# A change to a kernel

A Trainium2 kernel in raw Bass. Each change is traced through the code before it is run; then its result is given, and at the end why.

## The inputs

From the reference program:

~~~python
D_MODEL = 1024
BATCH = 1
SEQ = 256
DEPTH = 2
GRID_W = 64
CTX_LEN = 256
HEAD_DIM = 64
ROPE_THETA = 10000.0
NORM_EPS = 1e-6
Q_BLOCK = 128
ATTN_SCALE = HEAD_DIM ** -0.5
GDN_HEADS = 4
GDN_DK = 64
GDN_DV = 64
GDN_CONV = 5
GDN_CHUNK = 64
GDN_CONV_CH = 2 * GDN_HEADS * GDN_DK + GDN_HEADS * GDN_DV
MLA_HEADS = 4
MLA_Q_RANK = 256
MLA_KV_RANK = 128
MLA_NOPE = 64
MLA_ROPE = 32
MLA_V = 64
MLA_SCALE = (MLA_NOPE + MLA_ROPE) ** -0.5
SWA_HEADS = 4
SWA_KV_HEADS = 2
WINDOW = 128
GQA_HEADS = 4
GQA_KV_HEADS = 2
D_MIX = GDN_HEADS * GDN_DV + MLA_HEADS * MLA_V + SWA_HEADS * HEAD_DIM + GQA_HEADS * HEAD_DIM
IN_SPLITS = (
    GDN_HEADS * GDN_DK, GDN_HEADS * GDN_DK, GDN_HEADS * GDN_DV, GDN_HEADS * GDN_DV,
    2 * GDN_HEADS, 2 * GDN_HEADS,
    MLA_Q_RANK, MLA_KV_RANK, MLA_ROPE,
    SWA_HEADS * HEAD_DIM, SWA_KV_HEADS * HEAD_DIM, SWA_KV_HEADS * HEAD_DIM,
    GQA_HEADS * HEAD_DIM, GQA_KV_HEADS * HEAD_DIM, GQA_KV_HEADS * HEAD_DIM,
)
N_EXPERTS = 64
~~~

The reference program's inputs, by name, type and shape:

~~~text
x: float32 [1, 256, 1024]
c: float32 [1, 1024]
ctx: float32 [1, 256, 1024]
c_ctx: float32 [1024]
w_mod: float32 [2, 1024, 6144]
b_mod: float32 [2, 6144]
norm1_g: float32 [2, 1024]
norm2_g: float32 [2, 1024]
w_in: float32 [2, 1024, 2480]
gdn_conv_w: float32 [2, 5, 768]
gdn_a_log: float32 [2, 2, 4]
gdn_dt_bias: float32 [2, 2, 4]
gdn_norm_g: float32 [2, 64]
mla_qn_g: float32 [2, 256]
mla_kvn_g: float32 [2, 128]
mla_w_uq: float32 [2, 256, 384]
mla_w_ukv: float32 [2, 128, 512]
mla_qk_g: float32 [2, 2, 96]
swa_qk_g: float32 [2, 2, 64]
swa_sink: float32 [2, 4]
gqa_qk_g: float32 [2, 2, 64]
w_out: float32 [2, 1024, 1024]
router_w: float32 [2, 1024, 64]
router_bias: float32 [2, 64]
exp_w_gu: float32 [2, 64, 1024, 768]
exp_w_down: float32 [2, 64, 384, 1024]
shared_w_gu: float32 [2, 1024, 768]
shared_w_down: float32 [2, 384, 1024]
~~~

## The kernel

This version passes the check below. Parts that the changes do not touch are left out, as marked.

~~~python
from contextlib import ExitStack
import numpy as np
import concourse.bass as bass
from concourse import mybir
P = 128
D = 1024
KD = D // P
DEPTH = 2
CTX = 256
SEQ = 256
GRID_W = 64
HEADS = 4
HD = 64
THETA = 10000.0
EPS = 1e-6
D_IN = 2480
QKV = 768
REST = D_IN - QKV
NCHUNK = 4
CW = REST // NCHUNK
CONV = 5
MLA_QR, MLA_KVR, MLA_NOPE, MLA_ROPE, MLA_V = 256, 128, 64, 32, 64
MLA_D = MLA_NOPE + MLA_ROPE
WINDOW = 128
NE = 64
TOPK = 6
CODES = 8
DE = 384
KE = DE // P
ROUTED = 2.5
NT = 4
MIX = 1024
C_Z, C_A, C_B, C_MQ, C_MKV, C_MKR = 0, 256, 264, 272, 528, 656
C_SQ, C_SV, C_GQ, C_GV = 688, 1072, 1200, 1584
# ... lines 35 to 37 left out
ALU = mybir.AluOpType
ACT = mybir.ActivationFunctionType
AX = mybir.AxisListType.X
CONST = {}
# ... lines 42 to 48 left out
N_CONST = _at
NO_CODE = 1 << 20
def rope_table(rot, copies):
    rows = np.repeat(np.arange(SEQ // GRID_W), GRID_W)
    cols = np.tile(np.arange(GRID_W), SEQ // GRID_W)
    axis = rot // 2
    freq = THETA ** (-np.arange(0, axis, 2) / axis)
    sign = np.concatenate([-np.ones(axis // 2), np.ones(axis // 2)] * 2)
    ang = np.concatenate([rows[:, None] * freq] * 2 + [cols[:, None] * freq] * 2, axis=1)
    return np.tile(np.cos(ang), copies), np.tile(np.sin(ang) * sign, copies)
def constants():
    a = np.zeros((P, N_CONST), np.float32)
    i, j = np.arange(P)[:, None], np.arange(P)[None, :]
    def put(name, value):
        lo, hi = CONST[name]
        a[:, lo:hi] = value
# ... lines 65 to 71 left out
    for w in (32, 64, 128):
        put(f"m{w}", (i // w == j // w) & (i // (w // 2) != j // (w // 2)))
    q = np.arange(SEQ)[:, None]
    s = np.arange(SEQ)[None, :]
    far = np.where(np.abs(q - s) <= WINDOW, 0.0, -1e30)
    tiles = lambda t: t.reshape(2, P, -1).transpose(1, 0, 2).reshape(P, -1)
    put("window", tiles(far))
    cos, sin = rope_table(HD, 6)
    put("cos_hd", tiles(cos))
    put("sin_hd", tiles(sin))
    cos, sin = rope_table(MLA_ROPE, HEADS)
    put("cos_pe", tiles(cos))
    put("sin_pe", tiles(sin))
    put("experts", np.arange(NE)[None, :])
    return a
class Signal:
    def __init__(self, sem, steps, by=1):
        self.sem, self.by = sem, by
        self.base = [by * sum(steps[:u]) for u in range(len(steps))]
    def at(self, use, n):
        return self.base[use] + n * self.by
def build(nc, x, c, ctx, c_ctx, w_mod, b_mod, norm1_g, norm2_g, w_in, gdn_conv_w, gdn_a_log, gdn_dt_bias,
          gdn_norm_g, mla_qn_g, mla_kvn_g, mla_w_uq, mla_w_ukv, mla_qk_g, swa_qk_g, swa_sink, gqa_qk_g,
          w_out, router_w, router_bias, exp_w_gu, exp_w_down, shared_w_gu, shared_w_down, consts, out):
    with ExitStack() as stack:
        def sb(name, shape, dt=F32):
            return stack.enter_context(nc.sbuf_tensor(name, shape, dt))
        def dram(name, shape, dt=F32):
            return nc.dram_tensor(name, shape, dt, kind="Internal").ap()
        def sig(name, steps, by=1):
            return Signal(stack.enter_context(nc.semaphore(name)), steps, by)
        OUT_TILES = [[0, 1, 2, 3]] * (DEPTH - 1) + [[2, 3]]
        ALL = [0, 1, 2, 3]
        NOUT = [len(t) for t in OUT_TILES]
        ps = [stack.enter_context(nc.psum_tensor(f"bank{i}", [P, 512], F32)) for i in range(8)]
        xs = sb("xs", [P, NT, D])
        hreg = sb("hreg", [P, NT * D])
        htreg = sb("htreg", [P, NT * D])
        modreg = sb("modreg", [P, 6 * D])
        const = sb("const", [P, N_CONST])
        A_WORDS = 27648
        arena = sb("arena", [P, A_WORDS])
        stat = sb("stat", [P, 512])
        def carve(reg, at, *dims, part=P, dt=None):
            n = int(np.prod(dims))
            v = reg[0:part, at:at + n]
            if dt is not None:
                v = v.bitcast(dt)
            names = "abcd"[:len(dims)]
            if len(dims) == 1:
                return v
            return v.rearrange(f"p ({' '.join(names)}) -> p {' '.join(names)}",
                               **{k: d for k, d in zip(names[1:], dims[1:])})
        def K(name, *dims):
            lo, hi = CONST[name]
            return carve(const, lo, *(dims or (hi - lo,)))
        ident = K("ident")
        ones = K("ones")
        h = carve(hreg, 0, NT, D)
        mix = h
        acc = h
        hT = carve(htreg, 0, KD, NT * P)
        mod = carve(modreg, 0, 3, 2, D)
        wmod = [carve(arena, 4096 * b, KD, 512) for b in range(3)]
# ... lines 136 to 149 left out
        SM = {}
# ... lines 151 to 164 left out
        N_SMALL = len(small_src)
# ... lines 166 to 177 left out
        S = carve(arena, 6848 + 1024, HEADS, HD, part=HD)
# ... lines 179 to 226 left out
        NL = NE + 2
        lst = sb("lst", [P, NT, NL], U32)
        lsg = sb("lsg", [P, NT, NL], U32)
        gidx = sb("gidx", [P, 2, 1], U32)
        sidx = sb("sidx", [P, 2, 1], U32)
        hg = [carve(htreg, 1024 * b, D) for b in range(2)]
        hgT = [carve(htreg, 2048 + 1024 * b, KD, P) for b in range(2)]
        yo = [carve(modreg, 1024 * b, D) for b in range(2)]
# ... lines 235 to 239 left out
        h_d = dram("h_d", [NT * P, D])
        list_d = dram("list_d", [NT * P * NE, 1], U32)
        y_d = dram("y_d", [NT * P * CODES, D])
        LAYERS = range(DEPTH)
        one = [1] * DEPTH
        U = 2 * DEPTH
        n_norm = [NT if u % 2 == 0 else NOUT[u // 2] for u in range(U)]
        phase_done = sig("phase_done", [1])
        dve_step = stack.enter_context(nc.semaphore("dve_step"))
        act_step = stack.enter_context(nc.semaphore("act_step"))
        pool_go = stack.enter_context(nc.semaphore("pool_go"))
        pool_step = stack.enter_context(nc.semaphore("pool_step"))
# ... lines 252 to 264 left out
        h_ready = sig("h_ready", n_norm)
        hT_psum = sig("hT_psum", [2 * n for n in n_norm])
        hT_ready = sig("hT_ready", [2 * n for n in n_norm])
        small_loaded = sig("small_loaded", [N_SMALL + 6] * DEPTH, 16)
# ... lines 269 to 280 left out
        gate_act = sig("gate_act", [4] * DEPTH)
        qk_meansq = sig("qk_meansq", one)
        qk_std = sig("qk_std", one)
        qk_normed = sig("qk_normed", one)
        qkT_psum = sig("qkT_psum", [2 * NT] * DEPTH)
        qkT_ready = sig("qkT_ready", [2 * NT] * DEPTH)
        class Steps:
            def __init__(self, name, steps):
                self.steps = steps
                self.signal = sig(name, [len(steps) * NB] * DEPTH)
                self.sem = self.signal.sem
            def after(self, l, b, s):
                return self.signal.at(l, b * len(self.steps) + self.steps.index(s) + 1)
        NB = 2 * NT
        g_pe = Steps("gdn_pe", ["sums", "decay", "decayT", "kk", "kq", "aT", "n2", "n2T", "p1", "n4", "n4T", "p2", "n8",
                                "p3", "P32", "z32", "pz32", "P64", "z64", "pz64", "P128", "z128", "pz128", "ks",
                                "vn", "o", "s"])
        g_dve = Steps("gdn_dve", ["decay_in", "a", "n", "b", "qk", "pt0", "pt1", "pt2", "pt3", "pt32", "pt64", "pt128",
                                  "x", "vns", "out"])
        g_act = Steps("gdn_act", ["sums", "decay", "decayT", "n2", "n2T", "n4", "n4T", "n8", "P32", "z32", "P64", "z64",
                                  "P128", "z128", "vn"])
        state_zero = sig("state_zero", [2] * DEPTH)
# ... lines 303 to 315 left out
        hdT_ready = sig("hdT_ready", [6 * NT] * DEPTH)
        units = [[(m, hh, t) for m in ("mla", "swa", "gqa") for hh in range(HEADS) for t in OUT_TILES[l]] for l in LAYERS]
        NU = [len(u) for u in units]
        scores_psum = sig("scores_psum", NU)
# ... lines 320 to 345 left out
        sh_gu = sig("shared_gu_psum", NOUT)
        sh_silu = sig("shared_silu", NOUT)
        sh_act = sig("shared_act", NOUT)
        sh_aT_psum = sig("shared_actT_psum", NOUT)
        sh_aT = sig("shared_actT", NOUT)
        sh_dn = sig("shared_down_psum", NOUT)
        sh_y = sig("shared_y", [2 * n for n in NOUT])
        R = NOUT
        EX = {}
        for kind, steps, extra in (("first", [NE] * DEPTH, 1), ("more", [NE * (r - 1) for r in R], 0)):
            more = [s + extra for s in steps]
            half = [s // 2 for s in steps]
            EX[kind] = dict(
                w=[sig(f"{kind}_weights_loaded{b}", half, 32) for b in range(2)],
                g_idx=sig(f"{kind}_gather_idx", more), gathered=sig(f"{kind}_gathered", more, 16),
                hT_psum=sig(f"{kind}_slotT_psum", more), hT=sig(f"{kind}_slotT", more),
                gu=sig(f"{kind}_gu_psum", steps), silu=sig(f"{kind}_silu", steps), act=sig(f"{kind}_act", steps),
                aT_psum=sig(f"{kind}_actT_psum", steps), aT=sig(f"{kind}_actT", steps), dn=sig(f"{kind}_down_psum", steps),
                y=sig(f"{kind}_y", [2 * s for s in steps]), s_idx=sig(f"{kind}_scatter_idx", steps),
                scattered=[sig(f"{kind}_scattered{b}", half, 16) for b in range(2)])
        yrow_loaded = [sig(f"yrow_loaded{b}", [n // 2 for n in NOUT], 16) for b in range(2)]
        y_added = sig("y_added", NOUT)
        out_stored = sig("out_stored", [2], 16)
        phases = {}
        def phase_end(eng, name):
            n = phases[name] = phases.get(name, 0) + 1
            eng.drain().then_inc(phase_done.sem, 1)
            eng.wait_ge(phase_done.sem, 5 * n)
        def bc(ap, at, n):
            v = ap.unsqueeze(at)
            shape = list(v.shape)
            shape[at] = n
            return v.broadcast_to(shape)
        def heads4(ap, d=HD):
            if len(ap.shape) == 2:
                return ap.rearrange("p (g d) -> p g d", d=d)
            return ap.rearrange("p t (g d) -> p t g d", d=d)
        tok = lambda t: slice(t * P, (t + 1) * P)
        PHASES_OF_LAYER = ("norm 1, projection, DeltaNet's inputs, DeltaNet, latent projections, heads, attention, "
                           "output projection, norm 2, routing, experts, further slots, combination")
        def more_slots(eng, l, body, sems):
            big = eng.value_load(maxcnt[0:1, 0:1], min_val=0, max_val=NT * P)
            with eng.If(big > P):
                with eng.Fori(1, R[l]) as r:
                    with eng.Fori(0, NE // 2) as i:
                        for b in range(2):
                            body(EX["more"], l, r, 2 * i + b, r * NE + 2 * i + (b - NE), r * (NE // 2) + i - NE // 2, b)
            with eng.Else():
                for s, steps in sems:
                    eng.sem_inc(s.sem, steps * s.by)
            eng.nop()
        block = stack.enter_context(nc.Block())
        @block.sync
        def _(sp):
            sp.dma_start(const[:], consts).then_inc(start_loaded.sem, 16)
            sp.dma_start(xs[:, 0:2, :], ctx.rearrange("a (t p) d -> p (a t) d", p=P)).then_inc(start_loaded.sem, 16)
            sp.dma_start(xs[:, 2:4, :], x.rearrange("a (t p) d -> p (a t) d", p=P)).then_inc(start_loaded.sem, 16)
            with nc.allow_non_contiguous_dma(reason="conditioning vectors as columns"):
                sp.dma_start(ccol[:, 0, :], c_ctx.rearrange("(k p) -> p k", p=P)).then_inc(cond_loaded.sem, 16)
                sp.dma_start(ccol[:, 1, :], c.rearrange("a (k p) -> p (a k)", p=P)).then_inc(cond_loaded.sem, 16)
            for l in LAYERS:
                if l:
                    sp.wait_ge(modrow_stored.sem, modrow_stored.at(l - 1, 1))
# ... lines 409 to 422 left out
            def load_mod(l, half):
                for i in range(3):
                    for s in range(2):
                        j = 3 * half + i
                        sp.dma_start(mod[:, i, s, :], mod_d[l, s:s + 1, j * D:(j + 1) * D].broadcast_to([P, D])
                                     ).then_inc(mod_loaded.sem, 16)
            for l in LAYERS:
# ... lines 430 to 458 left out
                sp.dma_start(sdn, shared_w_down[l].rearrange("(k p) n -> p k n", p=P)).then_inc(shared_loaded.sem, 16)
                for i, t in enumerate(OUT_TILES[l]):
                    sp.wait_ge(h_ready.sem, h_ready.at(2 * l + 1, i + 1))
                    sp.dma_start(h_d[tok(i), :], h[:, t, :]).then_inc(h_stored.sem, 16)
                sp.wait_ge(h_stored.sem, h_stored.at(l, NOUT[l]))
                phase_end(sp, "sp")
# ... lines 465 to 470 left out
                def load_expert(X, e, b):
                    sp.dma_start(wgu[b], exp_w_gu[l, bass.ds(e, 1)].rearrange("e (k p) n -> p (e k) n", p=P)
                                 ).then_inc(X["w"][b].sem, 16)
                    sp.dma_start(wdn[b], exp_w_down[l, bass.ds(e, 1)].rearrange("e (k p) n -> p (e k) n", p=P)
                                 ).then_inc(X["w"][b].sem, 16)
                X = EX["first"]
                for b in range(2):
                    load_expert(X, b, b)
                with sp.Fori(1, NE // 2) as i:
                    for b in range(2):
                        sp.wait_ge(X["dn"].sem, X["dn"].at(l, 2 * i + (b - 1)))
                        load_expert(X, 2 * i + b, b)
                phase_end(sp, "sp")
                def load_more(X, l, r, e, n, m, b):
                    sp.wait_ge(X["dn"].sem, X["dn"].at(l, n))
                    load_expert(X, e, b)
                more_slots(sp, l, load_more, [(EX["more"]["w"][b], NE // 2 * (R[l] - 1)) for b in range(2)])
                phase_end(sp, "sp")
                for i in range(NOUT[l]):
                    if i >= 2:
                        sp.wait_ge(y_added.sem, y_added.at(l, i - 1))
                    sp.dma_start(yrow[i % 2], y_d.rearrange("(t p k) d -> t p k d", p=P, k=CODES)[i, :, 0:TOPK, :]
                                 ).then_inc(yrow_loaded[i % 2].sem, 16)
                phase_end(sp, "sp")
            for i in range(2):
                sp.dma_start(out[0, tok(i), :], xs[:, 2 + i, :]).then_inc(out_stored.sem, 16)
            sp.wait_ge(out_stored.sem, 32)
        @block.tensor
        def _(pe):
# ... lines 500 to 509 left out
            phase_end(pe, "pe")
            def norm(u, tiles):
                for i, t in enumerate(tiles):
                    pe.wait_ge(h_ready.sem, h_ready.at(u, i + 1))
                    for half in range(2):
                        n = 2 * i + half
                        if n >= 4:
                            pe.wait_ge(hT_ready.sem, hT_ready.at(u, n - 3))
                        for k in range(4):
                            last = pe.transpose(ps[n % 4][:, tok(k)], h[:, t, tok(4 * half + k)], ident)
                        last.then_inc(hT_psum.sem, 1)
            def up_norm(l):
                for t in range(NT):
# ... lines 523 to 541 left out
            for l in LAYERS:
# ... lines 543 to 586 left out
                    def done(ins):
                        ins.then_inc(g_pe.sem, 1)
                    def four(bank, lhs, rhs, w=P, rows=P, at=0):
                        for hh in range(HEADS):
                            last = mm(ps[bank][0:rows, at + hh * w:at + (hh + 1) * w], lhs(hh), rhs(hh), start=True, stop=True)
                        return last
# ... lines 593 to 656 left out
                def unit(u):
                    m, hh, t = units[l][u]
                    q_, k_ = {"mla": (mqT, mkT), "swa": (sqT, skT), "gqa": (gqT, gkT)}[m]
                    kh = hh if m == "mla" else hh // 2
                    nk = 4 if t >= 2 else 2
                    vcol = {"mla": None, "swa": C_SV, "gqa": C_GV}[m]
                    v = [mkv[:, s, hh * P + HD:(hh + 1) * P] if m == "mla" else pj[:, s, vcol + kh * HD:vcol + (kh + 1) * HD]
                         for s in range(nk)]
                    return q_[:, hh, tok(t)], k_[:, kh, 0:nk * P], v, nk
# ... lines 666 to 717 left out
                def shared_gu(i):
                    t = OUT_TILES[l][i]
                    if i >= 2:
                        pe.wait_ge(sh_act.sem, sh_act.at(l, i - 1))
                    for half in range(2):
                        for k in range(KD):
                            last = mm(ps[2 * (i % 2) + half][:, 0:DE], hT[:, k, tok(t)], sgu[:, k, DE * half:DE * (half + 1)],
                                      start=(k == 0), stop=(k == KD - 1))
                    last.then_inc(sh_gu.sem, 1)
# ... lines 727 to 753 left out
                def slots_transposed(X, n, b):
                    pe.wait_ge(X["gathered"].sem, X["gathered"].at(l, n + 1))
                    pe.wait_ge(X["hT"].sem, X["hT"].at(l, n))
                    for k in range(KD):
                        last = pe.transpose(ps[k // 4][:, tok(k % 4)], hg[b][:, tok(k)], ident)
                    last.then_inc(X["hT_psum"].sem, 1)
                def gate_up(X, n, m, b):
                    pe.wait_ge(X["w"][b].sem, X["w"][b].at(l, m + 1))
                    pe.wait_ge(X["hT"].sem, X["hT"].at(l, n + 1))
                    pe.wait_ge(X["act"].sem, X["act"].at(l, n))
                    for half in range(2):
                        for k in range(KD):
                            last = mm(ps[2 + half][:, 0:DE], hgT[b][:, k, :], wgu[b][:, k, DE * half:DE * (half + 1)],
                                      start=(k == 0), stop=(k == KD - 1))
                    last.then_inc(X["gu"].sem, 1)
                def down(X, n, b):
                    pe.wait_ge(X["act"].sem, X["act"].at(l, n + 1))
                    pe.wait_ge(X["aT"].sem, X["aT"].at(l, n))
                    for k in range(KE):
                        last = pe.transpose(ps[6][:, tok(k)], act_[:, tok(k)], ident)
                    last.then_inc(X["aT_psum"].sem, 1)
                    pe.wait_ge(X["aT"].sem, X["aT"].at(l, n + 1))
                    pe.wait_ge(X["y"].sem, X["y"].at(l, 2 * n))
                    for half in range(2):
                        for k in range(KE):
                            last = mm(ps[4 + half][:], actT[:, k, :], wdn[b][:, k, 512 * half:512 * half + 512],
                                      start=(k == 0), stop=(k == KE - 1))
                    last.then_inc(X["dn"].sem, 1)
                X = EX["first"]
                slots_transposed(X, 0, 0)
                with pe.Fori(0, NE // 2) as i:
                    for b in range(2):
                        n = 2 * i + b
                        gate_up(X, n, i, b)
                        slots_transposed(X, 2 * i + (b + 1), 1 - b)
                        down(X, n, b)
                phase_end(pe, "pe")
                def pe_more(X, l, r, e, n, m, b):
                    slots_transposed(X, n, b)
                    gate_up(X, n, m, b)
                    down(X, n, b)
                more_slots(pe, l, pe_more, [(EX["more"][s], NE * (R[l] - 1)) for s in ("hT_psum", "gu", "aT_psum", "dn")])
                phase_end(pe, "pe")
                phase_end(pe, "pe")
        @block.scalar
        def _(act):
            count = [0]
            def link(ins):
                count[0] += 1
                ins.then_inc(act_step, 1)
                act.wait_ge(act_step, count[0])
# ... lines 805 to 807 left out
            phase_end(act, "act")
            def norm(u, tiles):
                for i, t in enumerate(tiles):
                    fn(h[:, t, :], xs[:, t, :], ACT.Square, accum_out=stat[:, i:i + 1]).then_inc(squares_ready.sem, 1)
                act.wait_ge(meansq_ready.sem, meansq_ready.at(u, 1))
                fn(stat[:, 8:8 + len(tiles)], stat[:, 4:4 + len(tiles)], ACT.Sqrt).then_inc(std_ready.sem, 1)
                for i, t in enumerate(tiles):
                    for half in range(2):
                        act.wait_ge(hT_psum.sem, hT_psum.at(u, 2 * i + half + 1))
                        fn(hT[:, 4 * half:4 * half + 4, tok(t)], ps[(2 * i + half) % 4][:].rearrange("p (k n) -> p k n", k=4),
                           ACT.Copy).then_inc(hT_ready.sem, 1)
            for l in LAYERS:
                norm(2 * l, ALL)
                phase_end(act, "act")
                act.wait_ge(pads_ready.sem, pads_ready.at(l, 2))
# ... lines 823 to 850 left out
                    def copy(step, dst, bank, f=ACT.Copy, w=512):
                        act.wait_ge(g_pe.sem, g_pe.after(l, b, step))
                        fn(dst, ps[bank][:, 0:w], f).then_inc(g_act.sem, 1)
# ... lines 854 to 919 left out
                phase_end(act, "act")
                norm(2 * l + 1, OUT_TILES[l])
                phase_end(act, "act")
                act.wait_ge(router_psum.sem, router_psum.at(l, 1))
                fn(scores[:, 0:NOUT[l], :], ps[7][:, 0:NE * NOUT[l]].rearrange("p (t e) -> p t e", e=NE), ACT.Sigmoid
                   ).then_inc(sigmoid_ready.sem, 1)
                for i, t in enumerate(OUT_TILES[l]):
                    act.wait_ge(sh_gu.sem, sh_gu.at(l, i + 1))
                    if i:
# ... lines 929 to 934 left out
                phase_end(act, "act")
                def act_expert(X, l, r, e, n, m, b):
                    act.wait_ge(X["gu"].sem, X["gu"].at(l, n + 1))
                    act.wait_ge(X["act"].sem, X["act"].at(l, n))
                    fn(sgb, ps[2][:, 0:DE], ACT.Silu).then_inc(X["silu"].sem, 1)
                    act.wait_ge(X["aT_psum"].sem, X["aT_psum"].at(l, n + 1))
                    act.wait_ge(X["dn"].sem, X["dn"].at(l, n))
                    fn(actT, ps[6][:, 0:DE].rearrange("p (k n) -> p k n", k=KE), ACT.Copy).then_inc(X["aT"].sem, 1)
                    act.wait_ge(X["dn"].sem, X["dn"].at(l, n + 1))
                    act.wait_ge(X["scattered"][b].sem, X["scattered"][b].at(l, m))
                    fn(yo[b][:, 0:512], ps[4][:], ACT.Copy).then_inc(X["y"].sem, 1)
                with act.Fori(0, NE // 2) as i:
                    for b in range(2):
                        act_expert(EX["first"], l, 0, None, 2 * i + b, i, b)
                phase_end(act, "act")
                steps = NE * (R[l] - 1)
                more_slots(act, l, act_expert, [(EX["more"][s], steps) for s in ("silu", "aT", "y")])
                phase_end(act, "act")
                phase_end(act, "act")
        @block.vector
        def _(dve):
            count = [0]
            def link(ins):
                count[0] += 1
                ins.then_inc(dve_step, 1)
                dve.wait_ge(dve_step, count[0])
            tt, ts, stt, red = dve.tensor_tensor, dve.tensor_scalar, dve.scalar_tensor_tensor, dve.tensor_reduce
            for l in LAYERS:
                dve.wait_ge(modb_loaded.sem, modb_loaded.at(l, 6))
                for j in range(12):
# ... lines 965 to 974 left out
            phase_end(dve, "dve")
            def norm(u, tiles):
                n = len(tiles)
                dve.wait_ge(squares_ready.sem, squares_ready.at(u, n))
                ts(stat[:, 4:4 + n], stat[:, 0:n], 1.0 / D, EPS, ALU.mult, ALU.add).then_inc(meansq_ready.sem, 1)
                dve.wait_ge(std_ready.sem, std_ready.at(u, 1))
                link(dve.reciprocal(stat[:, 12:12 + n], stat[:, 8:8 + n]))
                dve.wait_ge(mod_loaded.sem, mod_loaded.at(u, 6))
                for i, t in enumerate(tiles):
                    s = t // 2
                    link(stt(h[:, t, :], xs[:, t, :], stat[:, 12 + i:13 + i], mod[:, 1, s, :], ALU.mult, ALU.mult))
                    tt(h[:, t, :], h[:, t, :], mod[:, 0, s, :], ALU.add).then_inc(h_ready.sem, 1)
            def group_meansq(dst, src, sq, d, eps=EPS, scale=None):
                link(tt(sq, src, src, ALU.mult))
                link(red(dst, sq, AX, ALU.add))
                return ts(dst, dst, 1.0 / d if scale is None else scale, eps, ALU.mult, ALU.add)
            for l in LAYERS:
# ... lines 992 to 1013 left out
                dve.wait_ge(gate_act.sem, gate_act.at(l, 2))
                ts(ge, ge, 1.0, None, ALU.add).then_inc(gate_in.sem, 1)
                dve.wait_ge(gate_act.sem, gate_act.at(l, 3))
                link(stt(gz, gz, 0.0, ge, ALU.max, ALU.add))
# ... lines 1018 to 1020 left out
                link(red(gsum, heads4(gsq), AX, ALU.add))
                ts(gsum, gsum, EPS, None, ALU.add).then_inc(qk_meansq.sem, 1)
                dve.wait_ge(qk_std.sem, qk_std.at(l, 1))
                link(dve.reciprocal(grs, grs))
# ... lines 1025 to 1028 left out
                for b in range(NB):
# ... lines 1030 to 1038 left out
                    def done(ins):
                        ins.then_inc(g_dve.sem, 1)
# ... lines 1041 to 1057 left out
                    done(tt(M_QK, M_QK, over_h(inc), ALU.mult))
                    dve.wait_ge(g_pe.sem, g_pe.after(l, b, "aT"))
                    link(stt(M_NT, bank(4), -1.0, over_h(K("b16")), ALU.mult, ALU.mult))
                    done(tt(M_PT, M_NT, over_h(ident), ALU.add))
# ... lines 1062 to 1134 left out
                def rope(v, cos, sin, n1, n2, d2):
                    a = carve(arena, 13040, n1, n2 * 2 * d2)
                    b = carve(arena, 13040 + 1024, n1, n2 * 2 * d2)
                    link(tt(a, v, cos, ALU.mult))
                    pair = lambda w: w.rearrange("p a (b q r) -> p a b q r", q=2, r=d2)
                    for q in range(2):
                        link(tt(pair(b)[:, :, :, q, :], pair(v)[:, :, :, 1 - q, :], pair(sin)[:, :, :, q, :], ALU.mult))
                    return tt(v, a, b, ALU.add)
# ... lines 1143 to 1153 left out
                for s in range(NU[l] + 2):
                    if s < NU[l]:
# ... lines 1156 to 1164 left out
                        if m == "swa":
                            link(stt(row[:, 0:1], row[:, 0:1], scale, srow("sink")[:, hh:hh + 1], ALU.mult, ALU.max))
                            scale = 1.0
                        ts(row[:, 1:2], row[:, 0:1], -scale, None, ALU.mult).then_inc(negmax_ready.sem, 1)
                    if s >= 2:
                        u = s - 2
# ... lines 1171 to 1202 left out
                for i in range(n_t):
# ... lines 1204 to 1206 left out
                    link(red(gate[:, i, 0:TOPK], ohp, AX, ALU.add))
                dve.nop().then_inc(mask_ready.sem, 1)
                link(red(gatesum[:, 0:n_t], gate[:, 0:n_t, 0:TOPK], AX, ALU.add))
                link(dve.reciprocal(gatesum[:, 0:n_t], gatesum[:, 0:n_t]))
# ... lines 1211 to 1229 left out
                dve.wait_ge(tail_ready.sem, tail_ready.at(l, 1))
                ts(lsg[:, 0:R[l], :], lst[:, 0:R[l], :], 3, None, ALU.logical_shift_right)
                phase_end(dve, "dve")
                def slots_copied(X, n, b):
                    dve.wait_ge(X["hT_psum"].sem, X["hT_psum"].at(l, n + 1))
                    link_n = dve.tensor_copy(hgT[b][:, 0:4, :], ps[0][:].rearrange("p (k n) -> p k n", k=4))
                    dve.tensor_copy(hgT[b][:, 4:8, :], ps[1][:].rearrange("p (k n) -> p k n", k=4)).then_inc(X["hT"].sem, 1)
                def times_up(X, n):
                    dve.wait_ge(X["silu"].sem, X["silu"].at(l, n + 1))
                    dve.wait_ge(X["aT_psum"].sem, X["aT_psum"].at(l, n))
                    tt(act_, sgb, ps[3][:, 0:DE], ALU.mult).then_inc(X["act"].sem, 1)
                def y_copied(X, n, m, b):
                    dve.wait_ge(X["dn"].sem, X["dn"].at(l, n + 1))
                    dve.wait_ge(X["scattered"][b].sem, X["scattered"][b].at(l, m))
                    dve.tensor_copy(yo[b][:, 512:1024], ps[5][:]).then_inc(X["y"].sem, 1)
                X = EX["first"]
                slots_copied(X, 0, 0)
                with dve.Fori(0, NE // 2) as i:
                    for b in range(2):
                        times_up(X, 2 * i + b)
                        slots_copied(X, 2 * i + (b + 1), 1 - b)
                        y_copied(X, 2 * i + b, i, b)
                phase_end(dve, "dve")
                def dve_more(X, l, r, e, n, m, b):
                    slots_copied(X, n, b)
                    times_up(X, n)
                    y_copied(X, n, m, b)
                more_slots(dve, l, dve_more, [(EX["more"][s], NE * (R[l] - 1)) for s in ("hT", "act", "y")])
                phase_end(dve, "dve")
                for i, t in enumerate(OUT_TILES[l]):
                    dve.wait_ge(yrow_loaded[i % 2].sem, yrow_loaded[i % 2].at(l, i // 2 + 1))
                    for k in range(TOPK):
                        ins = stt(acc[:, t, :], yrow[i % 2][:, k, :], gate[:, i, k:k + 1], acc[:, t, :], ALU.mult, ALU.add)
                        if k < TOPK - 1:
                            link(ins)
                        else:
                            ins.then_inc(y_added.sem, 1)
                    dve.wait_ge(y_added.sem, y_added.at(l, i + 1))
                    link(tt(acc[:, t, :], acc[:, t, :], mod[:, 2, t // 2, :], ALU.mult))
                    link(tt(xs[:, t, :], xs[:, t, :], acc[:, t, :], ALU.add))
                phase_end(dve, "dve")
        @block.gpsimd
        def _(pool):
            rows_bound = pool.to_reg(NT * P - 1)
            codes_bound = pool.to_reg(NT * P * CODES - 1)
            phase_end(pool, "pool")
            for l in LAYERS:
                phase_end(pool, "pool")
                pool.memset(conv_in[:, :, :, 0:2], 0.0).then_inc(pads_ready.sem, 1)
                pool.memset(conv_in[:, :, :, CTX + 2:CTX + 4], 0.0).then_inc(pads_ready.sem, 1)
                for _ in range(7):
                    phase_end(pool, "pool")
                phase_end(pool, "pool")
                n_t = NOUT[l]
                pool.memset(nocode, NO_CODE).then_inc(nocode_ready.sem, 1)
                pool.memset(lst[:, 0:R[l], NE:NL], NO_CODE).then_inc(tail_ready.sem, 1)
                pool.iota(code[:, 0:n_t, :], pattern=[[P * CODES, n_t], [1, CODES]], base=0, channel_multiplier=CODES
                          ).then_inc(code_ready.sem, 1)
                pool.wait_ge(code_ready.sem, code_ready.at(l, 1))
                pool.wait_ge(lists_cleared.sem, lists_cleared.at(l, 1))
                pool.wait_ge(addr_ready.sem, addr_ready.at(l, 1))
                for i in range(n_t):
                    for k in range(TOPK):
                        pool.indirect_dma_start(out=list_d, out_offset=bass.IndirectOffsetOnAxis(ap=addr[:, i, k:k + 1], axis=0),
                                                in_=code[:, i, k:k + 1], in_offset=None).then_inc(listed.sem, 16)
                phase_end(pool, "pool")
                def waited():
                    pool.sem_inc(pool_go, 1)
                def gather(X, r, e, n, b, free):
                    pool.wait_ge(X["hT_psum"].sem, X["hT_psum"].at(l, free))
                    pool.wait_ge(X["gathered"].sem, X["gathered"].at(l, n))
                    waited()
                    pool.tensor_copy(gidx[:, b, :], lsg[:, r, bass.ds(e, 1)]).then_inc(X["g_idx"].sem, 1)
                    pool.wait_ge(X["g_idx"].sem, X["g_idx"].at(l, n + 1))
                    waited()
                    pool.indirect_dma_start(out=hg[b], out_offset=None, in_=h_d,
                                            in_offset=bass.IndirectOffsetOnAxis(ap=gidx[:, b, :], axis=0),
                                            bounds_check=rows_bound, oob_is_err=False).then_inc(X["gathered"].sem, 16)
                def scatter(X, r, e, n, m, b):
                    pool.wait_ge(X["scattered"][b].sem, X["scattered"][b].at(l, m))
                    waited()
                    pool.tensor_copy(sidx[:, b, :], lst[:, r, bass.ds(e, 1)]).then_inc(X["s_idx"].sem, 1)
                    pool.wait_ge(X["s_idx"].sem, X["s_idx"].at(l, n + 1))
                    pool.wait_ge(X["y"].sem, X["y"].at(l, 2 * n + 2))
                    waited()
                    pool.indirect_dma_start(out=y_d, out_offset=bass.IndirectOffsetOnAxis(ap=sidx[:, b, :], axis=0),
                                            in_=yo[b], in_offset=None, bounds_check=codes_bound, oob_is_err=False
                                            ).then_inc(X["scattered"][b].sem, 16)
                X = EX["first"]
                for b in range(2):
                    pool.memset(hg[b], 0.0).then_inc(pool_step, 1)
                pool.wait_ge(pool_step, 2 * (l + 1))
                gather(X, 0, 0, 0, 0, 0)
                with pool.Fori(0, NE // 2) as i:
                    for b in range(2):
                        gather(X, 0, 2 * i + (b + 1), 2 * i + (b + 1), 1 - b, 2 * i + b)
                        scatter(X, 0, 2 * i + b, 2 * i + b, i, b)
                for b in range(2):
                    pool.wait_ge(X["scattered"][b].sem, X["scattered"][b].at(l, NE // 2))
                phase_end(pool, "pool")
                def pool_more(X, l, r, e, n, m, b):
                    gather(X, r, e, n, b, n)
                    scatter(X, r, e, n, m, b)
                steps = NE * (R[l] - 1)
                M = EX["more"]
                more_slots(pool, l, pool_more, [(M["g_idx"], steps), (M["gathered"], steps), (M["s_idx"], steps),
                                                (M["scattered"][0], steps // 2), (M["scattered"][1], steps // 2)])
                for b in range(2):
                    pool.wait_ge(M["scattered"][b].sem, M["scattered"][b].at(l, steps // 2))
                phase_end(pool, "pool")
                phase_end(pool, "pool")
_INS = ["x", "c", "ctx", "c_ctx", "w_mod", "b_mod", "norm1_g", "norm2_g", "w_in", "gdn_conv_w", "gdn_a_log",
        "gdn_dt_bias", "gdn_norm_g", "mla_qn_g", "mla_kvn_g", "mla_w_uq", "mla_w_ukv", "mla_qk_g", "swa_qk_g", "swa_sink",
        "gqa_qk_g", "w_out", "router_w", "router_bias", "exp_w_gu", "exp_w_down", "shared_w_gu", "shared_w_down"]
def kernel(**inputs):
    import concourse.bacc as bacc
    from concourse.bass_utils import run_bass_kernel_spmd
    nc = bacc.Bacc("TRN2", target_bir_lowering=False, num_devices=1)
    arrays, args = {}, []
    for name in _INS:
        a = np.ascontiguousarray(inputs[name])
        arrays[f"in_{name}"] = a
        args.append(nc.dram_tensor(f"in_{name}", a.shape, mybir.dt.from_np(a.dtype), kind="ExternalInput").ap())
    arrays["consts"] = constants()
    args.append(nc.dram_tensor("consts", [P, N_CONST], F32, kind="ExternalInput").ap())
    args.append(nc.dram_tensor("out_0", [1, SEQ, D], F32, kind="ExternalOutput").ap())
    build(nc, *args)
    r = run_bass_kernel_spmd(nc, [arrays], core_ids=[0])
    return r.results[0]["out_0"]
~~~

## The check

Each version is built for the chip and then run in the instruction-level simulator with its race detector on. The run must end, and the outputs must be finite and agree with the reference within bounds. A version can fail by a data race, a semaphore race, a deadlock, NaN or inf, wrong values, a read of memory that it has not written, or a refusal by the build. The simulator fills memory that was never written with NaN and refuses most reads of bytes that still belong to an earlier tile. The race detector takes semaphore waits and drains, with what follows from them, as order. Queue order serves between TensorE's matmuls and transposes, except in the row-tile case below; on another engine it does not order a compute instruction's write after an earlier compute instruction's read, whatever the distance. It also counts as data races, when nothing orders them, two engines on one PSUM bank and 32-partition quadrant, reads included; two matmuls from different row tiles of one tiling mode into one bank and quadrant; and two Pool instructions in which different Q7 cores both read or both write the same 16 partitions, the cores being counted from each operand's start partition. A wait on an engine's compute instruction covers its earlier compute instructions. Most reads of SBUF or PSUM bytes last written under another tensor's name are refused, padding included.

## Change 1, to the kernel above

~~~diff
--- before.py
+++ after.py
@@ -85,9 +85,9 @@
     put("experts", np.arange(NE)[None, :])
     return a
 class Signal:
-    def __init__(self, sem, steps, by=1):
-        self.sem, self.by = sem, by
-        self.base = [by * sum(steps[:u]) for u in range(len(steps))]
+    def __init__(self, sem, steps, by=1, start=0):
+        self.sem, self.by, self.start = sem, by, start
+        self.base = [start + by * sum(steps[:u]) for u in range(len(steps))]
     def at(self, use, n):
         return self.base[use] + n * self.by
 def build(nc, x, c, ctx, c_ctx, w_mod, b_mod, norm1_g, norm2_g, w_in, gdn_conv_w, gdn_a_log, gdn_dt_bias,
@@ -100,6 +100,10 @@
             return nc.dram_tensor(name, shape, dt, kind="Internal").ap()
         def sig(name, steps, by=1):
             return Signal(stack.enter_context(nc.semaphore(name)), steps, by)
+        started = []
+        def loop_sig(name, steps, by=1):
+            started.append(Signal(stack.enter_context(nc.semaphore(name)), steps, by, start=by))
+            return started[-1]
         OUT_TILES = [[0, 1, 2, 3]] * (DEPTH - 1) + [[2, 3]]
         ALL = [0, 1, 2, 3]
         NOUT = [len(t) for t in OUT_TILES]
@@ -287,10 +291,10 @@
         class Steps:
             def __init__(self, name, steps):
                 self.steps = steps
-                self.signal = sig(name, [len(steps) * NB] * DEPTH)
-                self.sem = self.signal.sem
+                self.counter = sig(name, [len(steps) * NB] * DEPTH)
+                self.sem = self.counter.sem
             def after(self, l, b, s):
-                return self.signal.at(l, b * len(self.steps) + self.steps.index(s) + 1)
+                return self.counter.at(l, b * len(self.steps) + self.steps.index(s) + 1)
         NB = 2 * NT
         g_pe = Steps("gdn_pe", ["sums", "decay", "decayT", "kk", "kq", "aT", "n2", "n2T", "p1", "n4", "n4T", "p2", "n8",
                                 "p3", "P32", "z32", "pz32", "P64", "z64", "pz64", "P128", "z128", "pz128", "ks",
@@ -356,13 +360,13 @@
             more = [s + extra for s in steps]
             half = [s // 2 for s in steps]
             EX[kind] = dict(
-                w=[sig(f"{kind}_weights_loaded{b}", half, 32) for b in range(2)],
-                g_idx=sig(f"{kind}_gather_idx", more), gathered=sig(f"{kind}_gathered", more, 16),
-                hT_psum=sig(f"{kind}_slotT_psum", more), hT=sig(f"{kind}_slotT", more),
-                gu=sig(f"{kind}_gu_psum", steps), silu=sig(f"{kind}_silu", steps), act=sig(f"{kind}_act", steps),
-                aT_psum=sig(f"{kind}_actT_psum", steps), aT=sig(f"{kind}_actT", steps), dn=sig(f"{kind}_down_psum", steps),
-                y=sig(f"{kind}_y", [2 * s for s in steps]), s_idx=sig(f"{kind}_scatter_idx", steps),
-                scattered=[sig(f"{kind}_scattered{b}", half, 16) for b in range(2)])
+                w=[loop_sig(f"{kind}_weights_loaded{b}", half, 32) for b in range(2)],
+                g_idx=loop_sig(f"{kind}_gather_idx", more), gathered=loop_sig(f"{kind}_gathered", more, 16),
+                hT_psum=loop_sig(f"{kind}_slotT_psum", more), hT=loop_sig(f"{kind}_slotT", more),
+                gu=loop_sig(f"{kind}_gu_psum", steps), silu=loop_sig(f"{kind}_silu", steps), act=loop_sig(f"{kind}_act", steps),
+                aT_psum=loop_sig(f"{kind}_actT_psum", steps), aT=loop_sig(f"{kind}_actT", steps), dn=loop_sig(f"{kind}_down_psum", steps),
+                y=loop_sig(f"{kind}_y", [2 * s for s in steps]), s_idx=loop_sig(f"{kind}_scatter_idx", steps),
+                scattered=[loop_sig(f"{kind}_scattered{b}", half, 16) for b in range(2)])
         yrow_loaded = [sig(f"yrow_loaded{b}", [n // 2 for n in NOUT], 16) for b in range(2)]
         y_added = sig("y_added", NOUT)
         out_stored = sig("out_stored", [2], 16)
@@ -381,8 +385,6 @@
                 return ap.rearrange("p (g d) -> p g d", d=d)
             return ap.rearrange("p t (g d) -> p t g d", d=d)
         tok = lambda t: slice(t * P, (t + 1) * P)
-        PHASES_OF_LAYER = ("norm 1, projection, DeltaNet's inputs, DeltaNet, latent projections, heads, attention, "
-                           "output projection, norm 2, routing, experts, further slots, combination")
         def more_slots(eng, l, body, sems):
             big = eng.value_load(maxcnt[0:1, 0:1], min_val=0, max_val=NT * P)
             with eng.If(big > P):
@@ -1270,6 +1272,10 @@
                 phase_end(dve, "dve")
         @block.gpsimd
         def _(pool):
+            by_dma = [EX[kind]["gathered"] for kind in EX] + [s for kind in EX for s in EX[kind]["scattered"]]
+            for s in started:
+                if s not in by_dma:
+                    pool.sem_inc(s.sem, s.start)
             rows_bound = pool.to_reg(NT * P - 1)
             codes_bound = pool.to_reg(NT * P * CODES - 1)
             phase_end(pool, "pool")
@@ -1295,6 +1301,14 @@
                 phase_end(pool, "pool")
                 def waited():
                     pool.sem_inc(pool_go, 1)
+                def rows_in(b, signal):
+                    pool.indirect_dma_start(out=hg[b], out_offset=None, in_=h_d,
+                                            in_offset=bass.IndirectOffsetOnAxis(ap=gidx[:, b, :], axis=0),
+                                            bounds_check=rows_bound, oob_is_err=False).then_inc(signal.sem, 16)
+                def rows_out(b, signal):
+                    pool.indirect_dma_start(out=y_d, out_offset=bass.IndirectOffsetOnAxis(ap=sidx[:, b, :], axis=0),
+                                            in_=yo[b], in_offset=None, bounds_check=codes_bound, oob_is_err=False
+                                            ).then_inc(signal.sem, 16)
                 def gather(X, r, e, n, b, free):
                     pool.wait_ge(X["hT_psum"].sem, X["hT_psum"].at(l, free))
                     pool.wait_ge(X["gathered"].sem, X["gathered"].at(l, n))
@@ -1302,9 +1316,7 @@
                     pool.tensor_copy(gidx[:, b, :], lsg[:, r, bass.ds(e, 1)]).then_inc(X["g_idx"].sem, 1)
                     pool.wait_ge(X["g_idx"].sem, X["g_idx"].at(l, n + 1))
                     waited()
-                    pool.indirect_dma_start(out=hg[b], out_offset=None, in_=h_d,
-                                            in_offset=bass.IndirectOffsetOnAxis(ap=gidx[:, b, :], axis=0),
-                                            bounds_check=rows_bound, oob_is_err=False).then_inc(X["gathered"].sem, 16)
+                    rows_in(b, X["gathered"])
                 def scatter(X, r, e, n, m, b):
                     pool.wait_ge(X["scattered"][b].sem, X["scattered"][b].at(l, m))
                     waited()
@@ -1312,13 +1324,18 @@
                     pool.wait_ge(X["s_idx"].sem, X["s_idx"].at(l, n + 1))
                     pool.wait_ge(X["y"].sem, X["y"].at(l, 2 * n + 2))
                     waited()
-                    pool.indirect_dma_start(out=y_d, out_offset=bass.IndirectOffsetOnAxis(ap=sidx[:, b, :], axis=0),
-                                            in_=yo[b], in_offset=None, bounds_check=codes_bound, oob_is_err=False
-                                            ).then_inc(X["scattered"][b].sem, 16)
+                    rows_out(b, X["scattered"][b])
                 X = EX["first"]
                 for b in range(2):
                     pool.memset(hg[b], 0.0).then_inc(pool_step, 1)
-                pool.wait_ge(pool_step, 2 * (l + 1))
+                pool.memset(gidx[:], NO_CODE).then_inc(pool_step, 1)
+                pool.memset(sidx[:], NO_CODE).then_inc(pool_step, 1)
+                pool.wait_ge(pool_step, 4 * (l + 1))
+                if l == 0:
+                    for Y in EX.values():
+                        rows_in(0, Y["gathered"])
+                        for b in range(2):
+                            rows_out(b, Y["scattered"][b])
                 gather(X, 0, 0, 0, 0, 0)
                 with pool.Fori(0, NE // 2) as i:
                     for b in range(2):
~~~

### Trace

1. The hunks in order.
   - `Signal` gains `start`; `base` and therefore every `at` shift by it.
   - `loop_sig` makes signals with `start=by` and collects them in `started`.
   - `Steps.signal` becomes `counter`.
   - All `EX` signals use `loop_sig`.
   - `PHASES_OF_LAYER` goes away.
   - Pool opens with `pool.sem_inc(s.sem, s.start)` for every started signal except `gathered` and `scattered`.
   - `rows_in` and `rows_out` factor out the two indirect DMAs.
   - New memsets fill `gidx` and `sidx`. `pool_step` is awaited at `4 * (l + 1)`.
   - At `l == 0`, six extra DMAs run over `hg[0]`, `yo[0]`, `yo[1]`, `gidx`, `sidx`, `h_d` and `y_d`.

2. Arithmetic of the offset. For `dn` of "first", `steps` is [64, 64], so `base` is [1, 65].
   - The first wait on `at(0, 0)` asks for 1, which Pool's increment supplies. After 64 downs the count is 65 and `at(1, 0)` is 65.
   - For `y`, `steps` is [128, 128], so `base` is [1, 129]. Scatter 0 waits for 3, which is the start plus the two copies. A middle trip, n = 31, waits for 65; the last, n = 63, waits for 129.
   - For `gathered`, `more` is [65, 65] and `by` is 16, so `base` is [16, 1056]. The dummy gives 16, and 65 gathers give 1056.
   - For `scattered[b]`, `half` is [32, 32], so `base` is [16, 528].
   - The `Else` increments of `more_slots` add `steps * s.by`, so the offset survives them.
   
   The counts agree.

3. Are Pool's starting increments ordered before the loops' own? They precede `phase_end(pool, "pool")`, whose `drain` increments `phase_done`, and every engine waits `5 * n` before going on. The expert loops are many phases later. `s not in by_dma` compares identities and excludes exactly six signals: `gathered` and two `scattered` for each of two kinds. Order closes through the barrier.

4. `weights_loaded` is among those raised by Pool, by 32, and SP's DMAs then use it. The Trainium skill's DMA page says a DMA semaphore must be 0 at first DMA use. The "first" weight semaphores hold 32 at their first load. The full increment would still arrive as 16 per DMA, so PE's wait of 32 + 32(m + 1) counts correctly: 64 after the first pair. The printed lines do not show whether the build or simulator enforces the zero rule on this HWDGE path. This stays a secondary risk.

5. The memsets. In each layer, two fill `hg` and two fill `gidx` and `sidx`, giving `pool_step` 4 and then 8, which matches the wait. The value `1 << 20` is exact, and both tensors are U32 in SBUF, legal for Pool.
   - In layer 1, do earlier reads of `gidx` stand open? PE's `slots_transposed` in the last trip waits for gather 64, `at(l, 65)`, and `phase_end` follows.
   - For `sidx`, Pool waits for both `scattered` signals before its barrier.
   
   Layer 1 closes.

6. What the dummies access. Indices of 1048576 exceed both 511 and 4095, with `oob_is_err=False`, so no row should land. `yo` lies in `modreg`, which `load_mod` wrote under that name. DVE awaited it in norm 2 through `mod_loaded.at(u, 6)`, and barriers follow. `hg` is written by the memsets and `pool_step` is awaited; `h_d` is stored before a barrier. There is no unwritten read in the printed lines.

7. Order of the dummies, by running layer 0. Pool issues "first" `rows_in(0)`, `rows_out(0)`, `rows_out(1)`, then "more" `rows_in(0)`, `rows_out(0)`, `rows_out(1)`. Next comes `gather(X, 0, 0, 0, 0, 0)` with `X = EX["first"]`.
   - It waits `hT_psum.at(0, 0)` = 1, met since the start.
   - It waits `gathered.at(0, 0)` = 16, which only the "first" dummy raises.
   - It then runs `pool.tensor_copy(gidx[:, b, :], ...)` with b = 0.

8. Does anything order that write after the "more" dummy's read of `gidx[:, 0, :]`? That DMA signals `EX["more"]["gathered"]`, which Pool does not await before the copy. The awaited "first" DMA was issued earlier, so its completion cannot cover the later one. `waited()` only increments `pool_go`. If the index read counts as Pool's own, queue order does not order a write after an earlier read under the check. If it counts as the DMA's, the DMA page gives only the completion semaphore as order. Neither reading closes the pair.

9. The same question on `hg[0]`. Two dummy gathers name it as destination with no wait between, and gather 0 names it again after waiting for only one of them. Rows out of bounds move nothing, so this pair counts only if the detector takes the whole destination pattern. The base kernel's alternating scatters into `y_d` suggest that rows may be resolved there. This conflict is possible rather than certain.

10. `sidx` and `yo`. `scatter` for b = 0 waits `first` `scattered[0]` = 16, then copies into `sidx[:, 0, :]`. The "more" `rows_out(0)` also read it, and its own signal is awaited only in further slots. Before that copy, Pool waits on `g_idx` raised by its own later `tensor_copy`, which covers index reads attributed to Pool; it does not cover a DMA's read. The first half of each `yo` is written by ACT and the second half by DVE after the "first" signals alone; the "more" dummies' source reads of `yo` lack a direct wait. The DMA page says an earlier descriptor has finished reading when a later one completes only within one queue of one SDMA engine. With every index out of bounds, whether `yo` is read at all is not shown.

11. Other places. `rows_in` and `rows_out` repeat the old operands, so the ordinary trips are unchanged. Each dummy gets its own semaphore with no other DMA in flight on it: gather 0 waits for 16 before adding, and scatter likewise. No semaphore race appears. Nor does a deadlock, since every initial threshold is supplied before its wait.

12. Weighing. The counting is sound and the values should be unaffected, because the dummies move no rows. The index buffer is the first exposed place: the "more" dummy reads `gidx[:, 0, :]`, and gather 0's `tensor_copy` overwrites it after a wait on the "first" dummy only. `hg[0]` follows with the same missing wait. The nonzero weight semaphore ranks below, since its enforcement is unseen. The forecast is a data race on the index buffer, with a pass possible if the detector takes the index read as finished at issue.

Verdict before the run: it fails with a data race (chance of passing: 33 in 100).

### Result

The version failed with a data race.

~~~text
RaceCondition: Single-core race (core 0)
WRITE(htreg) without proper synchronization with prior op WRITE(htreg) that updates first_gathered to 16, but this WRITE only waited on first_gathered >= 0. Both are SDMA packets (numbered per (queue, engine) ring, over the whole run, in the order their producers registered them): prior is packets on SWDGE queue 0 (qPoolDynamic) engines 0,1,2,3,4,5,6,7,8,9,10,11,12,13,14,15 (#24 on engine 0); current is packets on SWDGE queue 0 (qPoolDynamic) engines 0,1,2,3,4,5,6,7,8,9,10,11,12,13,14,15 (#27 on engine 0): same ring (engine 0), but no packet from #24 up to (not including) #27 carries DMB or WB [cut]
Prior Instruction I-10430 :  PL DMACopy wait:S[pool_step]>=4 out=[dt.float32@htreg_set:[[4096, 128], [1, 1024]]] in=[dt.float32@h_d_set:[[1024, 512], [1, 1024]], dt.uint32@gidx_set:[[2, 128], [1, 1]], R[Pool_val_511_10319]] queue=qPoolDynamic mode=Copy oob_is_err=False cce_op=AluOpType.bypass single_packet=False ant_dge_precooked=False  update:S[first_gathered]+=16
Current Instruction I-10433 :  PL DMACopy out=[dt.float32@htreg_set:[[4096, 128], [1, 1024]]] in=[dt.float32@h_d_set:[[1024, 512], [1, 1024]], dt.uint32@gidx_set:[[2, 128], [1, 1]], R[Pool_val_511_10319]] queue=qPoolDynamic mode=Copy oob_is_err=False cce_op=AluOpType.bypass single_packet=False ant_dge_precooked=False  update:S[more_gathered]+=16
~~~

## Trying a fix

Step 9 found it: both writes are the dummies' `rows_in(0, ...)` into `hg[0]`, in `htreg`, packets #24 (`first_gathered`) and #27 (`more_gathered`), with no wait between. Each dummy must complete before the next instruction; that also closes steps 8 and 10's pairs. The message is cut.

~~~diff
--- before.py
+++ after.py
@@ -1335,6 +1335,8 @@
                     for Y in EX.values():
                         rows_in(0, Y["gathered"])
+                        pool.wait_ge(Y["gathered"].sem, Y["gathered"].at(l, 0))
                         for b in range(2):
                             rows_out(b, Y["scattered"][b])
+                            pool.wait_ge(Y["scattered"][b].sem, Y["scattered"][b].at(l, 0))
                 gather(X, 0, 0, 0, 0, 0)
                 with pool.Fori(0, NE // 2) as i:
~~~

In layer 0 each of the six signals has `at(l, 0)` equal to 16, exactly what its own dummy supplies, so no wait can starve. Gather 0 then follows every dummy, and so do the later writes of `gidx`, `sidx`, `hg` and, through PE, `yo`. No count changes. What remains is a hidden fault: the weight semaphores that start at 32 before their first DMA, or a check on the dummies' skipped rows. A pass is likelier. Chance of passing: 80 in 100.

The patched version stopped with an error in the simulator.

~~~text
RuntimeError: Attempt to update semaphore #214 more_gathered but it's being used by a software dma
~~~

### A second try, on top of the first

The first fault is gone; the added waits let the run reach one that it hid. The new message refuses an update of `more_gathered`, which a software DMA already uses. Pool's opening loop skips that signal, so the only printed update of it that is not a DMA is `more_slots`' `Else`: `eng.sem_inc(s.sem, steps * s.by)`, with `M["gathered"]` and both `M["scattered"]` in Pool's list. Before the change no DMA had touched them when that branch ran. Now `for Y in EX.values():` runs dummies on all three in layer 0. A repair must leave them to whichever branch runs. Raising their start by `sem_inc` would leave the taken branch's first DMA a nonzero semaphore. So these three start at 0 without dummies; every other started signal keeps its start.

~~~diff
--- before.py
+++ after.py
@@ -360,12 +360,13 @@
             more = [s + extra for s in steps]
             half = [s // 2 for s in steps]
+            dma_sig = loop_sig if kind == "first" else sig
             EX[kind] = dict(
                 w=[loop_sig(f"{kind}_weights_loaded{b}", half, 32) for b in range(2)],
-                g_idx=loop_sig(f"{kind}_gather_idx", more), gathered=loop_sig(f"{kind}_gathered", more, 16),
+                g_idx=loop_sig(f"{kind}_gather_idx", more), gathered=dma_sig(f"{kind}_gathered", more, 16),
                 hT_psum=loop_sig(f"{kind}_slotT_psum", more), hT=loop_sig(f"{kind}_slotT", more),
                 gu=loop_sig(f"{kind}_gu_psum", steps), silu=loop_sig(f"{kind}_silu", steps), act=loop_sig(f"{kind}_act", steps),
                 aT_psum=loop_sig(f"{kind}_actT_psum", steps), aT=loop_sig(f"{kind}_actT", steps), dn=loop_sig(f"{kind}_down_psum", steps),
                 y=loop_sig(f"{kind}_y", [2 * s for s in steps]), s_idx=loop_sig(f"{kind}_scatter_idx", steps),
-                scattered=[loop_sig(f"{kind}_scattered{b}", half, 16) for b in range(2)])
+                scattered=[dma_sig(f"{kind}_scattered{b}", half, 16) for b in range(2)])
         yrow_loaded = [sig(f"yrow_loaded{b}", [n // 2 for n in NOUT], 16) for b in range(2)]
         y_added = sig("y_added", NOUT)
@@ -1333,5 +1334,5 @@
                 pool.wait_ge(pool_step, 4 * (l + 1))
                 if l == 0:
-                    for Y in EX.values():
+                    for Y in [EX["first"]]:
                         rows_in(0, Y["gathered"])
                         pool.wait_ge(Y["gathered"].sem, Y["gathered"].at(l, 0))
~~~

The three signals return to their form in the passing kernel: base 0, raised by the `Else` or by DMAs, and every `at` follows. The three "first" signals are raised by DMAs alone and keep base 16 with the awaited dummies. The `Else` on the remaining "more" signals adds to a start that no DMA made. The run already got past the first expert loops, as far as printed order shows; layer 1 could still hide a fault. A pass is likely. Chance of passing: 88 in 100.

The patched version passed the check.

The run confirms a pass, not on a chip. It cures both faults: the "first" dummies complete before gather 0, and no dummy touches the three "more" signals. Given up are their nonzero start and three dummies. No run tested each wait alone. "Each dummy must complete before the next instruction" is too strong: it must complete only before one that conflicts with it. What remained after the first try was neither of the two faults it named. "A repair must leave them to whichever branch runs" is too strong: an `Else` that raised them by DMAs was open. Which branch ran in layer 1 is not shown. By the simulator's rule, a loop in layer 0 followed by the `Else` in layer 1 would still be refused, as in the kernel before the change.

## Why change 1 failed

Sharing a ring does not by itself order two DMA writes; a wait for the earlier one's full completion increment does. The message and the Trainium skill's DMA page agree on this. In the passing kernel `gather` waits for `X["gathered"].at(l, n)` before the next one, and the dummies bypass `gather`.

The second fault has its own rule, which the simulator's refusal gives: while a semaphore is being used by a software DMA, an engine may not raise it. The message names no instruction, so the place is inferred: the only printed update of `more_gathered` by an engine is the `Else`. In the passing kernel no DMA had used the three "more" signals when layer 0's `Else` raised them.

Whether the missing order would harm a chip is unclear: every index is `NO_CODE`, beyond the bound, with `oob_is_err=False`, so the code intends that no row moves.

The trace in hindsight. The verdict of a data race was right, but step 12's forecast, "a data race on the index buffer", named the wrong place. Step 9 held the reported pair and is false in "This conflict is possible rather than certain". Step 12 is false in "The index buffer is the first exposed place": the two dummy gathers collide before gather 0's `tensor_copy`. The detector counts the whole of `hg[0]` although every index is out of bounds.

The trace missed the second fault. Step 2 says of the `Else` increments that "the offset survives them"; the sum is right, but the simulator refuses such an increment on a signal that a dummy DMA has used. Step 11 looked for a semaphore race and a deadlock, not for this.

The doubts about `gidx`, `sidx` and `yo` were not tested alone; in the patched version the waits on the "first" dummies and the absence of the "more" dummies close them. Of step 4's doubt, the pass shows that the check accepts "first" weight semaphores that hold 32 at their first load; for the chip it stays open. The counts for "first" in step 2 hold.

To carry over. When dummy DMAs are added to raise semaphores, list every pair of accesses that share bytes and of which at least one writes, sources and index buffers included, and find what orders them, such as a completion wait; indices meant to move no rows did not exempt the gather's destination in SBUF, `hg[0]`, in this check. Then list every other update of each semaphore, untaken branches included: in this check an engine may not raise one that is still being used by a software DMA, and here the completion of that DMA did not end the use.
